# A change to a kernel

A Trainium2 kernel in raw Bass. Each change is traced through the code before it is run; then its result is given, and at the end why.

## The inputs

From the reference program:

~~~python
D_MODEL = 1024
BATCH = 1
SEQ = 128
DEPTH = 4
DEC_BATCH = 1
DEC_SEQ = 256
PAST_LEN = 128
GRID_W = 64
N_MIXERS = 3
N_ATTN_LAYERS = (DEPTH + 2) // 3
N_CONV_LAYERS = (DEPTH + 1) // 3
N_HGRN_LAYERS = DEPTH // 3
N_MOD = 9
N_NORMS = 6
D_FF = 2816
FFN_RES = 0.5
ATTN_HEADS = 16
ATTN_KV_HEADS = 4
ATTN_GROUPS = ATTN_HEADS // ATTN_KV_HEADS
HEAD_DIM = 64
ATTN_DIM = ATTN_HEADS * HEAD_DIM
WINDOW = 128
BLOCK = 128
ATTN_SCALE = HEAD_DIM ** -0.5
ROPE_BASE = 10000.0
ROPE_PAIRS_PER_AXIS = HEAD_DIM // 4
CONV_WIDTH = 3
HGRN_HEADS = 8
HGRN_DK = 128
HGRN_DV = D_MODEL // HGRN_HEADS
HGRN_FD = HGRN_HEADS * HGRN_DK
CHUNK = 16
EPS = 1e-6
kernel_name = 'hybrid_diffusion_prefix_trunk_step'
_drawn_inputs = setup_inputs
def setup_inputs(seed: int = 0) -> dict:
    key = jax.random.key(seed)
    ks = jax.random.split(key, 24)
    nrm = lambda k, shape, s: jax.random.normal(k, shape, jnp.float32) * s
    D = D_MODEL
    qkv_dim = ATTN_DIM + 2 * ATTN_KV_HEADS * HEAD_DIM
    return {
        'x_prompt': nrm(ks[0], (BATCH, SEQ, D), 1.0),
        'x_sample': nrm(ks[1], (DEC_BATCH, DEC_SEQ, D), 1.0),
        'cache_k': nrm(ks[2], (DEC_BATCH, N_ATTN_LAYERS, PAST_LEN, ATTN_KV_HEADS, HEAD_DIM), 1.0),
        'cache_v': nrm(ks[3], (DEC_BATCH, N_ATTN_LAYERS, PAST_LEN, ATTN_KV_HEADS, HEAD_DIM), 1.0),
        'state_hgrn': nrm(ks[4], (DEC_BATCH, N_HGRN_LAYERS, 2, HGRN_HEADS, HGRN_DK, HGRN_DV), 0.5),
        'c': nrm(ks[5], (DEC_BATCH, D), 1.0),
        'c_ctx': nrm(ks[6], (D,), 1.0),
        'w_ada': nrm(ks[7], (DEPTH, D, N_MOD * D), 0.5 * D ** -0.5),
        'b_ada': nrm(ks[8], (DEPTH, N_MOD * D), 0.01),
        'norm_g': 1.0 + nrm(ks[9], (DEPTH, N_NORMS, D), 0.05),
        'w_ffn_in': nrm(ks[10], (DEPTH, 2, D, 2 * D_FF), D ** -0.5),
        'w_ffn_out': nrm(ks[11], (DEPTH, 2, D_FF, D), D_FF ** -0.5),
        'w_attn_qkv': nrm(ks[12], (N_ATTN_LAYERS, D, qkv_dim), D ** -0.5),
        'w_attn_o': nrm(ks[13], (N_ATTN_LAYERS, ATTN_DIM, D), ATTN_DIM ** -0.5),
        'attn_sink': nrm(ks[14], (N_ATTN_LAYERS, ATTN_HEADS), 1.0),
        'w_conv_in': nrm(ks[15], (N_CONV_LAYERS, D, 3 * D), D ** -0.5),
        'conv_w': nrm(ks[16], (N_CONV_LAYERS, CONV_WIDTH, D), CONV_WIDTH ** -0.5),
        'conv_b': nrm(ks[17], (N_CONV_LAYERS, D), 0.01),
        'w_conv_out': nrm(ks[18], (N_CONV_LAYERS, D, D), D ** -0.5),
        'w_hgrn_in': nrm(ks[19], (N_HGRN_LAYERS, D, 3 * HGRN_FD + 2 * D), D ** -0.5),
        'hgrn_lb': nrm(ks[20], (2, DEPTH, HGRN_FD), 1.0),
        'hgrn_norm_g': 1.0 + nrm(ks[21], (N_HGRN_LAYERS, HGRN_DV), 0.05),
        'w_hgrn_out': nrm(ks[22], (N_HGRN_LAYERS, D, D), D ** -0.5),
    }
def setup_inputs(seed=0):
    import zlib
    import numpy as np
    out = dict(_drawn_inputs(seed))
    spreads = {}
    factors = {'state_hgrn': 8.0, 'attn_sink': 8.0, 'conv_b': 22.205, 'hgrn_norm_g': 17.066}
    for name, (base, spread) in spreads.items():
        noise = np.random.default_rng([zlib.crc32(name.encode()), seed]).standard_normal(out[name].shape)
        drawn = base * np.exp(spread * noise) if base else spread * noise
        out[name] = jnp.asarray(drawn.astype(out[name].dtype))
    for name, factor in factors.items():
        out[name] = (out[name] * factor).astype(out[name].dtype)
    return out
~~~

## The kernel

This version passes the check below. Parts that the changes do not touch are left out, as marked.

~~~python
from contextlib import ExitStack
import numpy as np
import concourse.bass as bass
from concourse import mybir
F32 = mybir.dt.float32
F32R = mybir.dt.float32r
I32 = mybir.dt.int32
U8 = mybir.dt.uint8
ALU = mybir.AluOpType
ACT = mybir.ActivationFunctionType
AX_X = mybir.AxisListType.X
P = 128
D = 1024
DC = D // P
TP, TS = 128, 256
T = TP + TS
NT = T // P
DEPTH = 4
D_FF = 2816
FC = D_FF // P
N_MOD, N_NORMS = 9, 6
HEADS, KVH, HD = 16, 4, 64
EPS = 1e-6
GROUPS = ((0, TP), (TP, T))
GRID_W = 64
WINDOW = 128
HG = 8
HT = 11
SLOT = HT * P
ADA_COLS = 2 * P
ADA_ALL = DEPTH * N_MOD * D // ADA_COLS
ADA_FIRST = 2 * D // ADA_COLS
LEVELS = 7
CREDIT = 4
OUT_KINDS = ("ffn_out", "mix_out")
# ... lines 36 to 65 left out
    for lv in range(5):
# ... lines 67 to 72 left out
    def __init__(self, s, kind, groups, tiles, src, moving, ada):
        self.s, self.kind, self.groups, self.tiles = s, kind, groups, tiles
        self.src, self.moving, self.ada = src, moving, ada
        self.block0 = 0
        self.use0 = [0] * 4
        self.ada0 = 0
def build(nc, ins, outs, n_sub=12):
    W = ins
    sub_kind = ["ffn", "attn", "ffn", "ffn", "conv", "ffn", "ffn", "hgrn", "ffn", "ffn", "attn", "ffn"][:n_sub]
    N_SUB = len(sub_kind)
    def cols_of(w, first):
        v = w.rearrange("(k p) n -> p k n", p=P)
        return lambda i, j: v[:, :, bass.ds(first(i, j), P)]
# ... lines 86 to 135 left out
    def mods_needed(s, which):
        return (s // 3 * N_MOD + (s % 3) * 3 + which + 1) * DC // 2
    def mod_col(s, which):
        return (s // 3 * N_MOD + (s % 3) * 3 + which) * DC
    def norm_col(s, post):
        return (s // 3 * N_NORMS + (s % 3) * 2 + post) * DC
    at = [16544]
    end_of_sbuf = 229344
    def place(name, shape, dt, offset=None):
        size = int(np.prod(shape[1:])) * (1 if dt == U8 else 4)
        size = (size + 31) // 32 * 32
        if offset is None:
            offset = at[0]
            at[0] += size
            assert at[0] <= end_of_sbuf, (name, at[0])
        return nc.alloc_sbuf_tensor_at(name, shape, dt, offset=offset)
    def pool_of(*spans):
        spans = [list(x) for x in spans]
        def put(name, shape, dt=F32):
            size = (int(np.prod(shape[1:])) * (1 if dt == U8 else 4) + 31) // 32 * 32
            for sp in spans:
                if sp[0] + size <= sp[1]:
                    sp[0] += size
                    return place(name, shape, dt, sp[0] - size)
            raise ValueError(name)
        return put
# ... lines 162 to 177 left out
    tmp = place("tmp", [P, 4, T], F32)
# ... lines 179 to 187 left out
    misc = place("misc", [P, 113], F32)
    CW, CB, CC, CX, LB, NG = 0, 24, 32, 40, 48, 112
# ... lines 190 to 196 left out
    psum = [psum_stack.enter_context(nc.psum_tensor(f"bank{n}", [P, 512], F32)) for n in range(8)]
    ADA_ACC, ADA_T, STAT, SPREAD = 4, 5, 6, 7
    sem_stack = ExitStack()
    def sem(name):
        return sem_stack.enter_context(nc.semaphore(name))
# ... lines 202 to 220 left out
    def h2_base(s):
        return FC * sub_kind[:s].count("ffn")
    def stores_until(s):
        return 2 * sub_kind[:s].count("attn")
    def loop(eng, n, body):
        if n == 1:
            body(0)
        elif n > 1:
            with eng.Fori(0, n) as i:
                body(i)
# ... lines 231 to 233 left out
    VEC_ROWS = (128, 128, 32, 128, 64, 113)
    put = pool_of((x_at, x_end))
    yout = put("yout", [P, NT, D])
    TURNS_START, TURNS_END = 6 + DC, 2 * NT
    TURN_V_END = (TURNS_START + TURNS_END) // 2
    TURN_A_END = (TURNS_START + TURNS_END) // 2
    mix_hi_made, o_lo_made = sem("mix_hi_made"), sem("o_lo_made")
    o_hi, o_lo = h2_hi[:, 0:DC, :], h2_hi[:, DC:2 * DC, :]
    span = (x_at + 2 * 4 * DC * T, x_end)
    moving_of = {"h": (h_hi, h_lo), "h2": (h2_hi, h2_lo), "o": (o_hi, o_lo)}
    def mixer_number(s):
        return s // 3
    SEG = (T, P, T)
    SEG_AT = (0, T, T + P)
    KEYS = sum(SEG)
    KT_ALL = KEYS // P
    SCALE = HD ** -0.5
# ... lines 251 to 274 left out
    ROPE = KVH + DC
# ... lines 276 to 281 left out
    STEPS = HEADS + 3
    def attn_number(s):
        return s // 9
    def ada_at_step(s, st):
        n = (st - 2) // 2
        return core_ada0[s] + n if st >= 2 and st % 2 == 0 and n < core_ada[s] else None
# ... lines 288 to 291 left out
    HKIND = {"hgrn_q": 0, "hgrn_ff": 1, "hgrn_fb": 2, "hgrn_g": 3}
    LOW = 5
    PAIRS = HG // 2
    DIRS = 2
# ... lines 296 to 300 left out
    hg_g = put("hg_g", [P, HG, T])
# ... lines 302 to 304 left out
    DECAYS = [2 * T - (2 * T >> lv) - T for lv in range(1, LEVELS + 2)]
# ... lines 306 to 316 left out
    hg_low = [put(f"hg_low{z}", [P, NT, 32]) for z in range(2)]
    hg_mask = put("hg_mask", [P, DIRS, LOW, NT * 32], U8)
    hg_lb = put("hg_lb", [P, 8, DIRS * HG])
    lb_exp = put("lb_exp", [P, DIRS, DEPTH, HG])
    SCORE, HIGH, BYTOKEN, OUT = 0, 2, 4, 6
    def per_slot(name):
        return [sem(f"{name}{z}") for z in range(2)]
    mask_in, lb_step, sig_made = sem("mask_in"), sem("lb_step"), sem("sig_made")
    k_init, vh_made, v_turned, vt_copied = per_slot("k_init"), per_slot("vh_made"), per_slot("v_turned"), per_slot("vt_copied")
    Q_STEPS, K_STEPS, T_STEPS, SCORE_STEPS, LOW_STEPS = 2 + 2 * LEVELS + 2, 1 + 2 * LEVELS, LEVELS + 1, LEVELS + 1, 2 * LOW
    q_step, k_step, t_step, scr_done = per_slot("q_step"), per_slot("k_step"), per_slot("t_step"), per_slot("scr_done")
    diag_copied, low_read, s_copied, x_copied = (
        per_slot("diag_copied"), per_slot("low_read"), per_slot("s_copied"), per_slot("x_copied"))
    kr_turned, kt_copied, st_done, st_copied = (
        per_slot("kr_turned"), per_slot("kt_copied"), per_slot("st_done"), per_slot("st_copied"))
    o_done, o2_made, o_var, var_read, root_made, o_step = (
        per_slot("o_done"), per_slot("o2_made"), per_slot("o_var"), per_slot("var_read"), per_slot("root_made"),
        per_slot("o_step"))
    state_in, state_stored = per_slot("state_in"), per_slot("state_stored")
    def sp_core_start(sp, s):
        if sub_kind[s] == "attn":
            a = attn_number(s)
            sp.wait_ge(block_done, phases[s][0].block0 + CREDIT)
            sp.dma_start(attn_k[:, :], ins["k_attn"]).then_inc(attn_in, 16)
            ck = W["cache_k"][0, a].rearrange("s g d -> s g d")
            sp.dma_start(kc_raw[:, :, 0, :], ck).then_inc(attn_in, 16)
            sp.dma_start(kc_raw[:, :, 1, :], ck).then_inc(attn_in, 16)
            sp.dma_start(vc[:, :], W["cache_v"][0, a].rearrange("s g d -> s (g d)")).then_inc(attn_in, 16)
            sp.dma_start(sink[:, :], W["attn_sink"][a:a + 1, :].to_broadcast([P, HEADS])).then_inc(attn_in, 16)
        elif sub_kind[s] == "hgrn":
            sp_hgrn_start(sp, s)
    def sp_core(sp, s, load_ada, ada_layer):
        if sub_kind[s] == "attn":
            a = attn_number(s)
            sp.wait_ge(attn_turn_copied, 5 * a + 4)
            sp.dma_start(outs["new_k"][0, a].rearrange("s g d -> s (g d)"), k_new[:, :]).then_inc(out_stored, 16)
            sp.dma_start(outs["new_v"][0, a].rearrange("s g d -> s (g d)"), vt[:, 0, :]).then_inc(out_stored, 16)
            for n in range(core_ada0[s], core_ada0[s] + core_ada[s]):
                ada_layer[0] = n // (N_MOD * D // ADA_COLS)
                load_ada(n)
        elif sub_kind[s] == "hgrn":
            sp_hgrn_core(sp, s)
# ... lines 359 to 370 left out
        def turn(bank, sources):
            for q, src in enumerate(sources):
                last = nc.tensor.transpose(psum[bank][:, q * P:(q + 1) * P], src, ident)
            last.then_inc(attn_turned, 1)
# ... lines 375 to 406 left out
        def turn_probs(h):
            n = HEADS * a + h
            pe.wait_ge(p_normed, n + 1)
            if h == 0:
                pe.wait_ge(rope_sin, ROPE * (a + 1))
            else:
                pe.wait_ge(pt_copied_v, n)
                pe.wait_ge(pt_copied_a, n)
            for k in range(KT_ALL):
                last = nc.tensor.transpose(psum[2 + k // 4][:, k % 4 * P:(k % 4 + 1) * P],
                                           pr[:, h % 2, k * P:(k + 1) * P], ident)
            last.then_inc(pt_done, 1)
# ... lines 419 to 447 left out
    def act_mix(act, ph, i, half):
        A = nc.scalar.activation
        ja, jb = 2 * half, 2 * half + 1
        block = ph.block0 + 4 * i
        if ph.kind == "qkv":
            for j in (ja, jb):
                act.wait_ge(block_done, block + j + 1 + CREDIT)
                A(qkv[:, 4 * i + j, :], psum[j][:, 0:T], ACT.Copy).then_inc(bank_free[j], 1)
        elif ph.kind == "conv_z":
            act.wait_ge(block_done, block + ja + 1 + CREDIT)
            act.wait_ge(bank_free[jb], ph.use0[jb] + i + 1)
            A(tmp[:, half, :], psum[ja][:, 0:T], ACT.Copy).then_inc(bank_free[ja], 1)
        elif ph.kind.startswith("hgrn"):
            act_hgrn_mix(act, ph, i, half)
    def act_core(act, s, ada_copy):
        A = nc.scalar.activation
# ... lines 464 to 469 left out
        for n in range(5):
            act.wait_ge(attn_turned, 5 * a + n + 1)
            dst = (vt[:, n, :] if n < NT else k_new[:, :] if n == NT else kc[:, :, :].rearrange("p g s -> p (g s)"))
            A(dst, psum[n % 4][:, 0:(512 if n == 4 else 256)], ACT.Copy).then_inc(attn_turn_copied, 1)
        for g in range(KVH):
            act.wait_ge(k_dup_done, KVH * a + g + 1)
            A(kd[:, g, :], psum[g % 2][:, 0:T], ACT.Copy).then_inc(k_dup_copied, 1)
        for st in range(STEPS + 1):
            ada = ada_at_step(s, st)
            if ada is not None:
                ada_copy(ada)
            if 1 <= st <= HEADS:
                h = st - 1
                act.wait_ge(pt_done, HEADS * a + h + 1)
                if h >= 2:
                    act.wait_ge(pv_done, HEADS * a + h - 1)
                A(pt[:, h % 2, 512:KEYS], psum[3][:, 0:KEYS - 512], ACT.Copy).then_inc(pt_copied_a, 1)
            if st < HEADS:
                h = st
# ... lines 489 to 497 left out
            if st >= 4 and st % 2 == 0:
                c = st // 2 - 2
                act.wait_ge(pv_done, HEADS * a + 2 * c + 2)
                A(o_hi[:, c, :], psum[6 + c % 2][:, 0:T], ACT.Copy).then_inc(mix_hi_made, 1)
    def dve_mix(dve, ph, i, half):
        V = nc.vector
        ja, jb = 2 * half, 2 * half + 1
        block = ph.block0 + 4 * i
        if ph.kind == "conv_z":
            c = 2 * i + half
            dve.wait_ge(bank_free[ja], ph.use0[ja] + i + 2)
            dve.wait_ge(block_done, block + jb + 1 + CREDIT)
            V.tensor_tensor(conv_z[:, c, :], psum[jb][:, 0:T], tmp[:, half, :], ALU.mult).then_inc(bank_free[jb], 1)
            dve.wait_ge(bank_free[jb], ph.use0[jb] + i + 2)
            z, r = conv_z[:, c, :], conv_r[:, c, :]
            def tap(j):
                return misc[:, bass.ds(CW + j * DC + c, 1)]
            V.tensor_scalar(r, z, tap(1), misc[:, bass.ds(CB + c, 1)], ALU.mult, ALU.add).then_inc(conv_step, 1)
            n = 5 * c + 1
            for q, (j, (lo, hi)) in enumerate([(0, g) for g in GROUPS] + [(2, g) for g in GROUPS]):
                dve.wait_ge(conv_step, n + (0 if q == 0 else q - 1))
                dst, src = (slice(lo + 1, hi), slice(lo, hi - 1)) if j == 0 else (slice(lo, hi - 1), slice(lo + 1, hi))
                V.scalar_tensor_tensor(out=conv_r[:, c, dst], in0=conv_z[:, c, src], scalar=tap(j),
                                       in1=conv_r[:, c, dst], op0=ALU.mult, op1=ALU.add).then_inc(conv_step, 1)
        elif ph.kind == "conv_g":
            for j in (ja, jb):
# ... lines 524 to 526 left out
                if j < 2:
                    dve.wait_ge(conv_step, 5 * DC)
                V.tensor_tensor(tmp[:, j, :], psum[j][:, 0:T], conv_r[:, c, :], ALU.mult).then_inc(bank_free[j], 1)
                dve.wait_ge(bank_free[j], ph.use0[j] + i + 2)
                V.tensor_copy(o_hi[:, c, :], tmp[:, j, :]).then_inc(mix_hi_made, 1)
        elif ph.kind.startswith("hgrn"):
            dve_hgrn_mix(dve, ph, i, half)
    def dve_core(dve, s, mod_add):
        V = nc.vector
# ... lines 536 to 541 left out
        for r in range(ROPE):
            n = ROPE * a + r
            dst = kd[:, r, TP:T] if r < KVH else qkv[:, r - KVH, TP:T]
            dve.wait_ge(rope_rot, n + 1)
            V.tensor_tensor(rope_tmp[:, r % 2, :], psum[2 + r % 2][:, 0:TS], sin_t, ALU.mult).then_inc(rope_sin, 1)
            dve.wait_ge(rope_cos, n + 1)
            dve.wait_ge(rope_sin, n + 1)
            V.tensor_tensor(dst, dst, rope_tmp[:, r % 2, :], ALU.add).then_inc(rope_add, 1)
        dve.wait_ge(sink8_made, a + 1)
        for st in range(STEPS + 1):
            if st < HEADS:
# ... lines 553 to 563 left out
                dve.wait_ge(score_read, n + 1)
                V.tensor_scalar(soft[:, h % 2, 3:6], soft[:, h % 2, 0:3], -SCALE, None, ALU.mult).then_inc(neg_made, 1)
            ada = ada_at_step(s, st)
            if 1 <= st <= HEADS:
# ... lines 568 to 588 left out
            if st >= 4 and st % 2 == 0:
                c = st // 2 - 2
                dve.wait_ge(mix_hi_made, DC * mi + c + 1)
                V.tensor_tensor(o_lo[:, c, :], psum[6 + c % 2][:, 0:T], o_hi[:, c, :].bitcast(F32),
                                ALU.subtract).then_inc(o_lo_made, 1)
        dve.wait_ge(out_stored, 16 * stores_until(s + 1))
    def gp_mix(gp, ph, i):
        G = nc.gpsimd
        if ph.kind == "conv_g":
            for j in range(4):
                c = 4 * i + j
                gp.wait_ge(mix_hi_made, DC * mixer_number(ph.s) + c + 1)
                G.tensor_tensor(o_lo[:, c, :], tmp[:, j, :], o_hi[:, c, :].bitcast(F32),
                                ALU.subtract).then_inc(o_lo_made, 1)
    def gp_core(gp, s):
        G = nc.gpsimd
# ... lines 605 to 609 left out
        gp.wait_ge(attn_in, 16 * 5 * (a + 1))
        G.tensor_scalar(sink8[:, :], sink[:, :], 1.0 / SCALE, None, ALU.mult).then_inc(sink8_made, 1)
        for r in range(ROPE):
            gp.wait_ge(rope_rot, ROPE * a + r + 1)
            if r < KVH:
                gp.wait_ge(k_dup_copied, KVH * a + r + 1)
            dst = kd[:, r, TP:T] if r < KVH else qkv[:, r - KVH, TP:T]
            G.tensor_tensor(dst, dst, cos_t, ALU.mult).then_inc(rope_cos, 1)
    def halves(ap, b):
        return ap.rearrange("p (n two b) -> p n two b", two=2, b=b)
    def decay(z, d, h, lv, half):
        b = 1 << lv
        v = hg_f[d][:, h, :] if lv == 0 else hg_t[z][:, d, DECAYS[lv - 1]:DECAYS[lv]]
        return v.rearrange("p (n two) -> p n two", two=2)[:, :, half].unsqueeze(2).to_broadcast([P, T // (2 * b), b])
    def sp_hgrn_start(sp, s):
        sp.wait_ge(block_done, phases[s][0].block0 + CREDIT)
        sp.dma_start(hg_mask[:, :, :, :].rearrange("p d l q -> p (d l q)"), ins["k_masks"]).then_inc(mask_in, 16)
    def sp_hgrn_core(sp, s):
        sp.wait_ge(sig_made, 4 * HG)
        for z in range(2):
            sp.sem_inc(state_stored[z], 16)
        def body(i):
            for z in range(2):
                sp.wait_ge(o_done[z], i + 1)
                sp.dma_start(hg_in[z][:, :, :], W["state_hgrn"][0, 0, :, 2 * i + z].rearrange("e d v -> d e v")
                             ).then_inc(state_in[z], 16)
            for z in range(2):
                sp.wait_ge(st_copied[z], i + 2)
                sp.dma_start(outs["new_state"][0, 0, :, 2 * i + z].rearrange("e d v -> d e v"),
                             hg_out[z][:, :, :]).then_inc(state_stored[z], 16)
        loop(sp, PAIRS, body)
    def pe_hgrn_core(pe, s):
# ... lines 642 to 649 left out
        def blocks32(z, keys, queries, col):
            for t in range(NT):
                for g in range(4):
                    rows = slice(t * P + 32 * g, t * P + 32 * g + 32)
                    last = mm(psum[SCORE + z][32 * g:32 * g + 32, col + 32 * t:col + 32 * t + 32],
                              keys[:, rows], queries[:, rows], start=True, stop=True, tile_position=(0, 32 * g))
            return last
        def level(z, i, lv):
            if lv == 0:
                pe.wait_ge(k_init[z], 2 * i + 2)
            else:
                pe.wait_ge(k_step[z], K_STEPS * i + 1 + 2 * lv)
            pe.wait_ge(q_step[z], Q_STEPS * i + 2 + 2 * lv + 1)
            if lv < LOW:
                if lv == 0:
                    pe.wait_ge(diag_copied[z], i + 1)
                else:
                    pe.wait_ge(low_read[z], LOW_STEPS * i + 2 * lv)
                for d in range(DIRS):
                    last = blocks32(z, hg_kr[z][:, d, :], hg_qp[z][:, d, :], d * NT * 32)
                last.then_inc(scr_done[z], 1)
                return
            if lv == LOW:
                pe.wait_ge(var_read[z], i + 1)
            b = 1 << lv
            for t in range(NT):
                for n in range(P // b):
                    d = n % 2
                    m = n + 1 - 2 * d
                    last = mm(psum[HIGH + z][n * b:(n + 1) * b, t * P + m * b:t * P + (m + 1) * b],
                              hg_kr[z][:, d, t * P + n * b:t * P + (n + 1) * b],
                              hg_qp[z][:, d, t * P + m * b:t * P + (m + 1) * b],
                              start=True, stop=True, tile_position=(0, n * b))
            last.then_inc(scr_done[z], 1)
        def body(i):
# ... lines 685 to 691 left out
            for z in range(2):
                pe.wait_ge(k_step[z], K_STEPS * i + 1)
                pe.wait_ge(vh_made[z], 2 * i + 2)
                pe.wait_ge(x_copied[z], i + 1)
                blocks32(z, hg_ks[z][:, :], hg_qh[z][:, :], 0).then_inc(scr_done[z], 1)
            for lv in range(LEVELS):
                for z in range(2):
                    level(z, i, lv)
            for z in range(2):
                pe.wait_ge(k_step[z], K_STEPS * (i + 1))
                pe.wait_ge(q_step[z], Q_STEPS * (i + 1) - 2 + 1)
                pe.wait_ge(low_read[z], LOW_STEPS * (i + 1))
                for d in range(DIRS):
                    mm(psum[SCORE + z][:, d * P:(d + 1) * P], hg_kr[z][:, d, (1 + d) * P:(2 + d) * P],
                       hg_qp[z][:, d, (2 - d) * P:(3 - d) * P], start=True, stop=True)
                pe.wait_ge(vt_copied[z], i + 1)
                for d in range(DIRS):
                    last = nc.tensor.transpose(psum[BYTOKEN + z][:, d * P:(d + 1) * P], hg_kr[z][:, d, 0:P], ident)
                last.then_inc(kr_turned[z], 1)
            for z in range(2):
                pe.wait_ge(kt_copied[z], i + 1)
# ... lines 713 to 716 left out
            for z in range(2):
                pe.wait_ge(state_in[z], 16 * (i + 1))
                pe.wait_ge(q_step[z], Q_STEPS * (i + 1) + 1)
                pe.wait_ge(s_copied[z], 5 * (i + 1))
                pe.wait_ge(x_copied[z], i + 2)
                pe.wait_ge(o_step[z], 2 * i + 1)
                out = psum[OUT + z]
                mm(out[:, 0:P], hg_vt[z][:, 0, :], hg_s[z][:, 0:P], start=True, stop=True)
# ... lines 725 to 738 left out
    def act_lower_bound(act):
        A = nc.scalar.activation
        act.wait_ge(lb_step, 2)
        A(lb_exp[:, :, :, :], lb_exp[:, :, :, :], ACT.Exp).then_inc(lb_step, 1)
    def act_hgrn_mix(act, ph, i, half):
        A = nc.scalar.activation
        for j in (2 * half, 2 * half + 1):
            act.wait_ge(block_done, ph.block0 + 4 * i + j + 1 + CREDIT)
            if ph.kind == "hgrn_v":
                A(hg_v[:, 4 * i + j, :], psum[j][:, 0:T], ACT.Copy).then_inc(bank_free[j], 1)
            else:
                act.wait_ge(bank_free[j], ph.use0[j] + i + 1)
                A(tmp[:, j, :], psum[j][:, 0:T], ACT.Sigmoid).then_inc(sig_made, 1)
    def act_hgrn_core(act, s):
        A = nc.scalar.activation
# ... lines 754 to 758 left out
            act.wait_ge(bank_free[j], phases[s][-1].use0[j] + 1)
        def body(i):
            for z in range(2):
                act.wait_ge(kr_turned[z], i + 1)
                h = 2 * i + z
                for d in range(DIRS):
                    A(hg_kr[z][:, d, :], hg_f[d][:, h, :], ACT.Identity, bias=ones[:, 0:1],
                      scale=-1.0).then_inc(k_init[z], 1)
                act.wait_ge(v_turned[z], i + 1)
                A(hg_vh[z][:, :], hg_v[:, 2 * i + z, :], ACT.Copy).then_inc(vh_made[z], 1)
                act.wait_ge(o_done[z], i + 1)
                A(hg_qh[z][:, :], hg_q[:, 2 * i + z, :], ACT.Copy).then_inc(vh_made[z], 1)
            for z in range(2):
                act.wait_ge(v_turned[z], i + 2)
                A(hg_vt[z][:, :, :].rearrange("p t v -> p (t v)"), psum[BYTOKEN + z][:, 0:T],
                  ACT.Copy).then_inc(vt_copied[z], 1)
            for z in range(2):
                act.wait_ge(scr_done[z], SCORE_STEPS * i + 1)
                A(hg_low[z][:, :, :].rearrange("p t q -> p (t q)"), psum[SCORE + z][:, 0:NT * 32],
                  ACT.Copy).then_inc(diag_copied[z], 1)
            for z in range(2):
                act.wait_ge(scr_done[z], SCORE_STEPS * i + 1 + LEVELS)
                A(hg_s[z][:, :], psum[HIGH + z][:, 0:T], ACT.Copy).then_inc(s_copied[z], 1)
                act.wait_ge(low_read[z], LOW_STEPS * (i + 1))
                act.wait_ge(s_copied[z], 5 * i + 1)
                for g in range(4):
                    rows = slice(32 * g, 32 * g + 32)
                    A(hg_s[z][rows, :].rearrange("p (t q) -> p t q", t=NT)[:, :, rows], hg_low[z][rows, :, :],
                      ACT.Copy).then_inc(s_copied[z], 1)
            for z in range(2):
                act.wait_ge(kr_turned[z], i + 2)
                A(hg_kt[z][:, :, :].rearrange("p d k -> p (d k)"), psum[BYTOKEN + z][:, 0:2 * P],
                  ACT.Copy).then_inc(kt_copied[z], 1)
                A(hg_x[z][:, :, :].rearrange("p d k -> p (d k)"), psum[SCORE + z][:, 0:2 * P],
                  ACT.Copy).then_inc(x_copied[z], 1)
            for z in range(2):
                act.wait_ge(st_done[z], i + 1)
                act.wait_ge(state_stored[z], 16 * (i + 1))
                A(hg_out[z][:, :, :].rearrange("p d v -> p (d v)"), psum[BYTOKEN + z][:, 0:2 * P],
                  ACT.Copy).then_inc(st_copied[z], 1)
            for z in range(2):
                act.wait_ge(o_done[z], i + 2)
                A(hg_o2[z][:, :], psum[OUT + z][:, 0:T], ACT.Square).then_inc(o2_made[z], 1)
            for z in range(2):
                act.wait_ge(o_step[z], 2 * i + 3)
                act.wait_ge(sig_made, 4 * HG)
                A(o_hi[:, 2 * i + z, :], tmp[:, 2 + z, :], ACT.Copy).then_inc(mix_hi_made, 1)
        loop(act, PAIRS, body)
    def dve_lower_bound(dve):
        V = nc.vector
        row = misc[:, LB:LB + DIRS * DEPTH * HG].rearrange("p (d l c) -> p d l c", d=DIRS, l=DEPTH)
        def cols(n):
            return hg_lb[:, n, :].rearrange("p (d c) -> p d c", d=DIRS)
        MAX, SUM, TOP, LOWER, REST = range(5)
        V.tensor_reduce(cols(MAX), row.rearrange("p d l c -> p d c l"), AX_X, ALU.max).then_inc(lb_step, 1)
        dve.wait_ge(lb_step, 1)
        V.tensor_tensor(lb_exp[:, :, :, :], row, cols(MAX).unsqueeze(2).to_broadcast([P, DIRS, DEPTH, HG]),
                        ALU.subtract).then_inc(lb_step, 1)
        dve.wait_ge(lb_step, 3)
        V.tensor_reduce(cols(SUM), lb_exp[:, :, :, :].rearrange("p d l c -> p d c l"), AX_X,
                        ALU.add).then_inc(lb_step, 1)
        V.tensor_tensor(cols(TOP), lb_exp[:, :, 1, :], lb_exp[:, :, 2, :], ALU.add).then_inc(lb_step, 1)
        dve.wait_ge(lb_step, 5)
        V.reciprocal(hg_lb[:, SUM, :], hg_lb[:, SUM, :]).then_inc(lb_step, 1)
        dve.wait_ge(lb_step, 6)
        V.tensor_tensor(hg_lb[:, LOWER, :], hg_lb[:, TOP, :], hg_lb[:, SUM, :], ALU.mult).then_inc(lb_step, 1)
        dve.wait_ge(lb_step, 7)
        V.tensor_scalar(hg_lb[:, REST, :], hg_lb[:, LOWER, :], -1.0, 1.0, ALU.mult, ALU.add).then_inc(lb_step, 1)
    def dve_hgrn_mix(dve, ph, i, half):
        V = nc.vector
        if ph.kind == "hgrn_v":
            return
        for j in (2 * half, 2 * half + 1):
            c = 4 * i + j
            dve.wait_ge(sig_made, HKIND[ph.kind] * HG + c + 1)
            if ph.kind in ("hgrn_ff", "hgrn_fb"):
                d = HKIND[ph.kind] - 1
                dve.wait_ge(lb_step, 8)
                V.tensor_scalar(hg_f[d][:, c, :], tmp[:, j, :], hg_lb[:, 4, bass.ds(d * HG + c, 1)],
                                hg_lb[:, 3, bass.ds(d * HG + c, 1)], ALU.mult, ALU.add).then_inc(bank_free[j], 1)
            elif ph.kind == "hgrn_q":
                V.scalar_tensor_tensor(out=hg_q[:, c, :], in0=psum[j][:, 0:T], scalar=P ** -0.5, in1=tmp[:, j, :],
                                       op0=ALU.mult, op1=ALU.mult).then_inc(bank_free[j], 1)
            else:
                V.tensor_tensor(hg_g[:, c, :], psum[j][:, 0:T], tmp[:, j, :], ALU.mult).then_inc(bank_free[j], 1)
    def dve_hgrn_core(dve, s):
        V = nc.vector
# ... lines 846 to 853 left out
        def body(i):
            for z in range(2):
                h = 2 * i + z
                dve.wait_ge(o_done[z], i + 1)
                for d in range(DIRS):
                    V.tensor_tensor(hg_qp[z][:, d, :], hg_q[:, h, :], hg_f[d][:, h, :], ALU.mult).then_inc(q_step[z], 1)
            for lv in range(LEVELS):
                for z in range(2):
                    h = 2 * i + z
                    dve.wait_ge(scr_done[z], SCORE_STEPS * i + 2 + lv)
                    dve.wait_ge(q_step[z], Q_STEPS * i + 2 + 2 * lv + 1)
                    if lv > 0:
                        dve.wait_ge(t_step[z], T_STEPS * i + 1 + lv)
                    for d in range(DIRS):
                        if lv == 0 and d == 0:
                            dve.wait_ge(diag_copied[z], i + 1)
                        elif lv < LOW:
                            dve.wait_ge(low_read[z], LOW_STEPS * i + 2 * lv + d)
                        part = halves(hg_qp[z][:, d, :], 1 << lv)[:, :, 1 - d]
                        V.tensor_tensor(part, part, decay(z, d, h, lv, d), ALU.mult).then_inc(q_step[z], 1)
                        if lv < LOW:
                            V.copy_predicated(hg_low[z][:, :, :].rearrange("p t q -> p (t q)"), hg_mask[:, d, lv, :],
                                              psum[SCORE + z][:, d * NT * 32:(d + 1) * NT * 32]).then_inc(low_read[z], 1)
            for z in range(2):
                dve.wait_ge(kr_turned[z], i + 2)
                dve.wait_ge(t_step[z], T_STEPS * (i + 1))
                dve.wait_ge(q_step[z], Q_STEPS * (i + 1) - 2 + 1)
                for d in range(DIRS):
                    far = hg_qp[z][:, d, (2 - d) * P:(3 - d) * P]
                    at = DECAYS[LEVELS - 1] + 1 + d
                    V.tensor_scalar(far, far, hg_t[z][:, d, at:at + 1], None, ALU.mult).then_inc(q_step[z], 1)
            for z in range(2):
                dve.wait_ge(o_var[z], i + 1)
                V.tensor_scalar(hg_r[z][:, :], psum[HIGH + z][:, 0:T], 1.0 / P, EPS, ALU.mult,
                                ALU.add).then_inc(var_read[z], 1)
            for z in range(2):
                h = 2 * i + z
                dve.wait_ge(root_made[z], i + 1)
                V.tensor_tensor(tmp[:, z, :], psum[OUT + z][:, 0:T], hg_r[z][:, :], ALU.mult).then_inc(o_step[z], 1)
                dve.wait_ge(o_step[z], 2 * i + 2)
                dve.wait_ge(o_lo_made, DC * mi + h - 1 + CREDIT)
                V.scalar_tensor_tensor(out=tmp[:, 2 + z, :], in0=tmp[:, z, :], scalar=misc[:, NG:NG + 1],
                                       in1=hg_g[:, h, :], op0=ALU.mult, op1=ALU.mult).then_inc(o_step[z], 1)
        loop(dve, PAIRS, body)
    def gp_hgrn_core(gp, s):
        G = nc.gpsimd
        mi = mixer_number(s)
        half_b = m_half[:, 0:1].to_broadcast([P, T])
        def body(i):
            for z in range(2):
                gp.wait_ge(k_init[z], 2 * i + 2)
                G.tensor_tensor(hg_ks[z][:, :], hg_kr[z][:, 0, :], hg_kr[z][:, 1, :], ALU.add).then_inc(k_step[z], 1)
            for lv in range(LEVELS):
                for z in range(2):
                    if lv == 0:
                        gp.wait_ge(q_step[z], Q_STEPS * i + 1)
                    gp.wait_ge(scr_done[z], SCORE_STEPS * i + 2 + lv)
                    gp.wait_ge(k_step[z], K_STEPS * i + 1 + 2 * lv)
                    h = 2 * i + z
                    if lv == 0:
                        for d in range(DIRS):
                            f = hg_f[d][:, h, :].rearrange("p (n two) -> p n two", two=2)
                            G.tensor_tensor(hg_t[z][:, d, 0:DECAYS[1]], f[:, :, 0], f[:, :, 1],
                                            ALU.mult).then_inc(t_step[z], 1)
                    else:
                        gp.wait_ge(t_step[z], T_STEPS * i + 1 + lv)
                        t = hg_t[z][:, :, DECAYS[lv - 1]:DECAYS[lv]].rearrange("p d (n two) -> p d n two", two=2)
                        G.tensor_tensor(hg_t[z][:, :, DECAYS[lv]:DECAYS[lv + 1]], t[:, :, :, 0], t[:, :, :, 1],
                                        ALU.mult).then_inc(t_step[z], 1)
                    for d in range(DIRS):
                        part = halves(hg_kr[z][:, d, :], 1 << lv)[:, :, d]
                        G.tensor_tensor(part, part, decay(z, d, h, lv, 1 - d), ALU.mult).then_inc(k_step[z], 1)
            for z in range(2):
                gp.wait_ge(var_read[z], i + 2)
                G.tensor_tensor(hg_r[z][:, :], hg_r[z][:, :], half_b, ALU.pow).then_inc(root_made[z], 1)
            for z in range(2):
                gp.wait_ge(mix_hi_made, DC * mi + 2 * i + z + 1)
                h = 2 * i + z
                G.tensor_tensor(o_lo[:, h, :], tmp[:, 2 + z, :], o_hi[:, h, :].bitcast(F32),
                                ALU.subtract).then_inc(o_lo_made, 1)
        loop(gp, PAIRS, body)
# ... lines 935 to 937 left out
    def _(sp):
        def load_block(ph, i, j):
            b = ph.block0 + 4 * i + j
            sp.wait_ge(w_lo_made, b - 3 + CREDIT)
            dst = raw[:, j, 0:ph.tiles * P].rearrange("p (k n) -> p k n", n=P)
            sp.dma_start(dst, ph.src(i, j)).then_inc(raw_landed[j], 16)
        ada_views = [W["w_ada"].rearrange("l (h k p) n -> h p l k n", h=2, p=P)[h] for h in range(2)]
        ADA_PER_LAYER = N_MOD * D // ADA_COLS
        def load_ada(n, first=False):
            for h in range(2):
                if not first:
                    sp.wait_ge(ada_used[h], n)
                sp.dma_start(ada_raw[:, h, :, :], ada_src(n, h)).then_inc(ada_landed[h], 16)
        w_ada_flat = W["w_ada"]
        def ada_src(n, h):
            layer = ada_layer[0]
            col = (n - layer * ADA_PER_LAYER) * ADA_COLS
            v = w_ada_flat[layer, h * (D // 2):(h + 1) * (D // 2), :].rearrange("(k p) n -> p k n", p=P)
            return v[:, :, bass.ds(col, ADA_COLS)]
# ... lines 957 to 959 left out
            def body_at(lo, hi, ada_on, layer):
                ada_layer[0] = layer
                def body(i0):
                    i = i0 + lo
                    for j in range(4):
                        load_block(ph, i, j)
                    if ada_on:
                        load_ada(ph.ada0 + i)
                loop(sp, hi - lo, body)
# ... lines 969 to 1049 left out
        def ada_products(n, first=False):
            for h in range(2):
                pe.wait_ge(ada_landed[h], 16 * (n + 1))
                if h == 0 and not first:
                    pe.wait_ge(ada_copied, n)
                for g in range(4):
                    last = mm(psum[ADA_ACC][32 * g:32 * g + 32, 0:ADA_COLS], cond[:, 4 * h + g, :],
                              ada_raw[:, h, g, :], start=(h == 0), stop=(h == 1), tile_position=(0, 32 * g))
                last.then_inc(ada_used[h], 1)
        def ada_turn(n, first=False):
            pe.wait_ge(ada_copied, n + 1)
            if not first:
                pe.wait_ge(mods_made, n)
            for c in range(2):
                last = mm(psum[ADA_T][:, 2 * c:2 * c + 2], ada_rows[:, c * P:(c + 1) * P], sel,
                          start=True, stop=True)
            last.then_inc(ada_turned, 1)
        def run_phase(ph):
            def body(i):
                if ph.ada:
                    ada_products(ph.ada0 + i)
                block_products(ph, i, 0)
                block_products(ph, i, 1)
                if ph.ada:
                    ada_turn(ph.ada0 + i)
                block_products(ph, i, 2)
                block_products(ph, i, 3)
            loop(pe, ph.groups, body)
        def stats(source, n):
            for t in range(NT):
                last = mm(psum[STAT][:, t:t + 1], source[:, t * P:(t + 1) * P], one_k, start=True, stop=True)
            last.then_inc(stat_done, 1)
        def spread(n):
            pe.wait_ge(diag_made, n + 1)
            mm(psum[SPREAD][:, 0:T], ones[:, :], diag[:, :, :].rearrange("p t q -> p (t q)"),
               start=True, stop=True).then_inc(spread_done, 1)
# ... lines 1086 to 1099 left out
        def turn(n, source, rows):
            bank = n % 4
            if n >= 4:
                pe.wait_ge(turn_copied_v if n % 2 == 0 else turn_copied_a, (n - 4) // 2 + 1)
            for q, src in enumerate(source):
                last = nc.tensor.transpose(psum[bank][:, q * P:q * P + rows], src, base_k[0:rows, 0:rows])
            last.then_inc(turn_done, 1)
# ... lines 1107 to 1132 left out
    def _(act):
        A = nc.scalar.activation
        def split(ph, i, j):
            b = ph.block0 + 4 * i + j
            act.wait_ge(raw_landed[j], 16 * (ph.block0 // 4 + i + 1))
            act.wait_ge(block_done, b - 3 + CREDIT)
            n = ph.tiles * P
            A(w_hi[:, j, 0:n], raw[:, j, 0:n], ACT.Copy).then_inc(w_hi_made, 1)
        def split_next(ph):
            nxt = following[id(ph)]
            if nxt is not None:
                split(nxt, 0, 0)
                split(nxt, 0, 1)
        def ada_copy(n, first=False):
            act.wait_ge(ada_used[1], n + 1)
            if not first:
                act.wait_ge(ada_turned, n)
            A(ada_rows[:, :], psum[ADA_ACC][:, 0:ADA_COLS], ACT.Copy).then_inc(ada_copied, 1)
        def out_tile(ph, m, bank, block):
            act.wait_ge(block_done, block + 1 + CREDIT)
            act.wait_ge(acc_made, DC * ph.s + m + 1)
            for g, (a, b) in enumerate(GROUPS):
                A(og[:, m, a:b], psum[bank][:, a:b], ACT.Identity, scale=g_out[:, m, g:g + 1])
            A(sq[:, bank // 2 % 2 if ph.kind == "ffn_out" else bank % 2, :], psum[bank][:, 0:T],
              ACT.Square).then_inc(sq_out_made, 1)
        def evac(ph, i, half):
            ja, jb = 2 * half, 2 * half + 1
            block = ph.block0 + 4 * i
            if ph.kind == "ffn_in":
                act.wait_ge(block_done, block + ja + 1 + CREDIT)
                act.wait_ge(bank_free[jb], ph.use0[jb] + i + 1)
                A(tmp[:, half, :], psum[ja][:, 0:T], ACT.Silu).then_inc(bank_free[ja], 1)
            elif ph.kind == "ffn_out":
                if half == 0:
# ... lines 1167 to 1176 left out
            def body(i):
                split(ph, i, 2)
                split(ph, i, 3)
                if ph.ada:
                    ada_copy(ph.ada0 + i)
                evac(ph, i, 0)
                split(ph, i + 1, 0)
                split(ph, i + 1, 1)
                evac(ph, i, 1)
# ... lines 1186 to 1194 left out
        def boundary(s):
# ... lines 1196 to 1204 left out
            for c in range(DC):
# ... lines 1206 to 1211 left out
                last.then_inc(hm_made, 1)
        def turn_copy(n, dst, src):
            act.wait_ge(turn_done, n + 1)
            A(dst, src, ACT.Copy).then_inc(turn_copied_a, 1)
        act.sem_inc(sq_out_made, CREDIT)
        for n, dst in ((1, b_cols[:, 128:256]), (3, g_cols[:, 0:128]), (5, misc[:, :])):
            turn_copy(n, dst, psum[n % 4][:, 0:VEC_ROWS[n]])
        act.wait_ge(turn_copied_a, 3)
        act.wait_ge(cond_made, 1)
        A(cond[:, :, 0], misc[:, CX:CX + DC], ACT.Silu).then_inc(cond_made, 1)
        A(cond[:, :, 1], misc[:, CC:CC + DC], ACT.Silu).then_inc(cond_made, 1)
        for c in range(1, DC, 2):
            turn_copy(6 + c, y[:, c, :], psum[(6 + c) % 4][:, 0:T])
# ... lines 1225 to 1239 left out
    def _(dve):
        V = nc.vector
        def split(ph, i, j):
            b = ph.block0 + 4 * i + j
            dve.wait_ge(w_hi_made, b + 1)
            n = ph.tiles * P
            V.tensor_tensor(w_lo[:, j, 0:n], raw[:, j, 0:n], w_hi[:, j, 0:n].bitcast(F32),
                            ALU.subtract).then_inc(w_lo_made, 1)
        def split_next(ph):
            nxt = following[id(ph)]
            if nxt is not None:
                split(nxt, 0, 0)
                split(nxt, 0, 1)
        def mod_add(n):
            dve.wait_ge(ada_turned, n + 1)
            bias = b_cols[:, bass.ds(2 * n, 2)].unsqueeze(2).to_broadcast([P, 2, 2])
            V.tensor_tensor(mod[:, bass.ds(2 * n, 2), :], psum[ADA_T][:, 0:4].rearrange("p (c g) -> p c g", g=2),
                            bias, ALU.add).then_inc(mods_made, 1)
        def evac(ph, i, half):
            ja, jb = 2 * half, 2 * half + 1
            block = ph.block0 + 4 * i
            if ph.kind == "ffn_in":
# ... lines 1262 to 1265 left out
                V.tensor_tensor(tmp[:, 2 + half, :], psum[jb][:, 0:T], tmp[:, half, :],
                                ALU.mult).then_inc(bank_free[jb], 1)
                dve.wait_ge(bank_free[jb], ph.use0[jb] + i + 2)
                V.tensor_copy(h2_hi[:, pair, :], tmp[:, 2 + half, :]).then_inc(h2_hi_made, 1)
# ... lines 1270 to 1272 left out
            def body(i):
                split(ph, i, 2)
                split(ph, i, 3)
                evac(ph, i, 0)
                if ph.ada:
                    mod_add(ph.ada0 + i)
                split(ph, i + 1, 0)
                split(ph, i + 1, 1)
                evac(ph, i, 1)
# ... lines 1282 to 1290 left out
        def rms(n, cols):
            V.tensor_scalar(r_var, cols, EPS, None, ALU.add).then_inc(var_made, 1)
            dve.wait_ge(std_made, n + 1)
            V.tensor_tensor(diag[:, :, :], ident.unsqueeze(1).to_broadcast([P, NT, P]),
                            r_std.unsqueeze(2).to_broadcast([P, NT, P]), ALU.mult).then_inc(diag_made, 1)
# ... lines 1296 to 1300 left out
                def scaled(c):
                    if c >= 4:
                        dve.wait_ge(y_made_v if c % 2 == 0 else y_made_p, 4 * (s - 1) + c // 2 - 1)
                    V.tensor_tensor(tmp[:, c % 4, :], og[:, c, :], psum[SPREAD][:, 0:T],
                                    ALU.mult).then_inc(t_made, 1)
# ... lines 1306 to 1319 left out
            def normed(c):
                if c >= 2:
                    dve.wait_ge(hm_made, DC * s + c - 1)
                V.tensor_tensor(tmp[:, c % 2, :], y[:, c, :], psum[SPREAD][:, 0:T], ALU.mult).then_inc(u_made, 1)
# ... lines 1324 to 1329 left out
        def turn_copy(n, dst, src):
            dve.wait_ge(turn_done, n + 1)
            V.tensor_copy(dst, src).then_inc(turn_copied_v, 1)
# ... lines 1333 to 1339 left out
        for n, dst in ((0, b_cols[:, 0:128]), (2, b_cols[:, 256:288]), (4, g_cols[:, 128:192])):
# ... lines 1341 to 1361 left out
    def _(gp):
        G = nc.gpsimd
# ... lines 1364 to 1382 left out
        def root(n):
            gp.wait_ge(var_made, n + 1)
            G.tensor_tensor(r_std, r_var, m_half, ALU.pow).then_inc(std_made, 1)
# ... lines 1386 to 1399 left out
        def add_squares(ph, m, place):
            gp.wait_ge(sq_out_made, DC * ph.s + m + 1 + CREDIT)
            gp.wait_ge(acc_made, DC * ph.s + m + 2)
            G.tensor_tensor(acc[:, :], acc[:, :], sq[:, place, :], ALU.add).then_inc(acc_made, 1)
# ... lines 1404 to 1440 left out
INPUTS = ["x_prompt", "x_sample", "cache_k", "cache_v", "state_hgrn", "c", "c_ctx", "w_ada", "b_ada", "norm_g",
          "w_ffn_in", "w_ffn_out", "w_attn_qkv", "w_attn_o", "attn_sink", "w_conv_in", "conv_w", "conv_b",
          "w_conv_out", "w_hgrn_in", "hgrn_lb", "hgrn_norm_g", "w_hgrn_out"]
OUTPUTS = [("y_prompt", (1, TP, D)), ("y_sample", (1, TS, D)), ("new_k", (1, 2, TP, KVH, HD)),
           ("new_v", (1, 2, TP, KVH, HD)), ("new_state", (1, 1, 2, HG, P, P))]
def kernel(**inputs):
    import concourse.bacc as bacc
    from concourse.bass_utils import run_bass_kernel_spmd
    nc = bacc.Bacc("TRN2", target_bir_lowering=False, num_devices=1)
    arrays = {name: np.ascontiguousarray(inputs[name]) for name in INPUTS}
    arrays.update(host_constants())
    ins = {name: nc.dram_tensor(name, a.shape, mybir.dt.from_np(a.dtype), kind="ExternalInput").ap()
           for name, a in arrays.items()}
    outs = {name: nc.dram_tensor(name, shape, F32, kind="ExternalOutput").ap() for name, shape in OUTPUTS}
    build(nc, ins, outs)
    results = run_bass_kernel_spmd(nc, [arrays], core_ids=[0]).results[0]
    return tuple(results[name] for name, _ in OUTPUTS)
~~~

## The check

Each version is built for the chip and then run in the instruction-level simulator with its race detector on. The run must end, and the outputs must be finite and agree with the reference within bounds. A version can fail by a data race, a semaphore race, a deadlock, NaN or inf, wrong values, a read of memory that it has not written, or a refusal by the build. The simulator fills memory that was never written with NaN and refuses most reads of bytes that still belong to an earlier tile. The race detector takes semaphore waits and drains, with what follows from them, as order. Queue order serves between TensorE's matmuls and transposes, except in the row-tile case below; on another engine it does not order a compute instruction's write after an earlier compute instruction's read, whatever the distance. It also counts as data races, when nothing orders them, two engines on one PSUM bank and 32-partition quadrant, reads included; two matmuls from different row tiles of one tiling mode into one bank and quadrant; and two Pool instructions in which different Q7 cores both read or both write the same 16 partitions, the cores being counted from each operand's start partition. A wait on an engine's compute instruction covers its earlier compute instructions. Most reads of SBUF or PSUM bytes last written under another tensor's name are refused, padding included.

## Change 1, to the kernel above

~~~diff
--- before.py
+++ after.py
@@ -323,10 +323,10 @@
         return [sem(f"{name}{z}") for z in range(2)]
     mask_in, lb_step, sig_made = sem("mask_in"), sem("lb_step"), sem("sig_made")
     k_init, vh_made, v_turned, vt_copied = per_slot("k_init"), per_slot("vh_made"), per_slot("v_turned"), per_slot("vt_copied")
-    Q_STEPS, K_STEPS, T_STEPS, SCORE_STEPS, LOW_STEPS = 2 + 2 * LEVELS + 2, 1 + 2 * LEVELS, LEVELS + 1, LEVELS + 1, 2 * LOW
+    Q_AT = [2 + 2 * lv + 2 * min(lv, LOW) for lv in range(LEVELS + 1)]
+    Q_STEPS, K_STEPS, T_STEPS, SCORE_STEPS = Q_AT[LEVELS] + 2, 1 + 2 * LEVELS, LEVELS + 1, LEVELS + 1
     q_step, k_step, t_step, scr_done = per_slot("q_step"), per_slot("k_step"), per_slot("t_step"), per_slot("scr_done")
-    diag_copied, low_read, s_copied, x_copied = (
-        per_slot("diag_copied"), per_slot("low_read"), per_slot("s_copied"), per_slot("x_copied"))
+    diag_copied, s_copied, x_copied = per_slot("diag_copied"), per_slot("s_copied"), per_slot("x_copied")
     kr_turned, kt_copied, st_done, st_copied = (
         per_slot("kr_turned"), per_slot("kt_copied"), per_slot("st_done"), per_slot("st_copied"))
     o_done, o2_made, o_var, var_read, root_made, o_step = (
@@ -659,12 +659,10 @@
                 pe.wait_ge(k_init[z], 2 * i + 2)
             else:
                 pe.wait_ge(k_step[z], K_STEPS * i + 1 + 2 * lv)
-            pe.wait_ge(q_step[z], Q_STEPS * i + 2 + 2 * lv + 1)
+            pe.wait_ge(q_step[z], Q_STEPS * i + Q_AT[lv] + 1)
             if lv < LOW:
                 if lv == 0:
                     pe.wait_ge(diag_copied[z], i + 1)
-                else:
-                    pe.wait_ge(low_read[z], LOW_STEPS * i + 2 * lv)
                 for d in range(DIRS):
                     last = blocks32(z, hg_kr[z][:, d, :], hg_qp[z][:, d, :], d * NT * 32)
                 last.then_inc(scr_done[z], 1)
@@ -699,8 +697,7 @@
                     level(z, i, lv)
             for z in range(2):
                 pe.wait_ge(k_step[z], K_STEPS * (i + 1))
-                pe.wait_ge(q_step[z], Q_STEPS * (i + 1) - 2 + 1)
-                pe.wait_ge(low_read[z], LOW_STEPS * (i + 1))
+                pe.wait_ge(q_step[z], Q_STEPS * i + Q_AT[LEVELS] + 1)
                 for d in range(DIRS):
                     mm(psum[SCORE + z][:, d * P:(d + 1) * P], hg_kr[z][:, d, (1 + d) * P:(2 + d) * P],
                        hg_qp[z][:, d, (2 - d) * P:(3 - d) * P], start=True, stop=True)
@@ -765,6 +762,7 @@
                     A(hg_kr[z][:, d, :], hg_f[d][:, h, :], ACT.Identity, bias=ones[:, 0:1],
                       scale=-1.0).then_inc(k_init[z], 1)
                 act.wait_ge(v_turned[z], i + 1)
+                act.wait_ge(o_step[z], 2 * i + 1)
                 A(hg_vh[z][:, :], hg_v[:, 2 * i + z, :], ACT.Copy).then_inc(vh_made[z], 1)
                 act.wait_ge(o_done[z], i + 1)
                 A(hg_qh[z][:, :], hg_q[:, 2 * i + z, :], ACT.Copy).then_inc(vh_made[z], 1)
@@ -779,7 +777,7 @@
             for z in range(2):
                 act.wait_ge(scr_done[z], SCORE_STEPS * i + 1 + LEVELS)
                 A(hg_s[z][:, :], psum[HIGH + z][:, 0:T], ACT.Copy).then_inc(s_copied[z], 1)
-                act.wait_ge(low_read[z], LOW_STEPS * (i + 1))
+                act.wait_ge(q_step[z], Q_STEPS * i + Q_AT[LOW] + 1)
                 act.wait_ge(s_copied[z], 5 * i + 1)
                 for g in range(4):
                     rows = slice(32 * g, 32 * g + 32)
@@ -799,10 +797,6 @@
             for z in range(2):
                 act.wait_ge(o_done[z], i + 2)
                 A(hg_o2[z][:, :], psum[OUT + z][:, 0:T], ACT.Square).then_inc(o2_made[z], 1)
-            for z in range(2):
-                act.wait_ge(o_step[z], 2 * i + 3)
-                act.wait_ge(sig_made, 4 * HG)
-                A(o_hi[:, 2 * i + z, :], tmp[:, 2 + z, :], ACT.Copy).then_inc(mix_hi_made, 1)
         loop(act, PAIRS, body)
     def dve_lower_bound(dve):
         V = nc.vector
@@ -861,23 +855,23 @@
                 for z in range(2):
                     h = 2 * i + z
                     dve.wait_ge(scr_done[z], SCORE_STEPS * i + 2 + lv)
-                    dve.wait_ge(q_step[z], Q_STEPS * i + 2 + 2 * lv + 1)
+                    dve.wait_ge(q_step[z], Q_STEPS * i + Q_AT[lv] + 1)
                     if lv > 0:
                         dve.wait_ge(t_step[z], T_STEPS * i + 1 + lv)
                     for d in range(DIRS):
                         if lv == 0 and d == 0:
                             dve.wait_ge(diag_copied[z], i + 1)
-                        elif lv < LOW:
-                            dve.wait_ge(low_read[z], LOW_STEPS * i + 2 * lv + d)
+                        elif d == 1 and lv < LOW:
+                            dve.wait_ge(q_step[z], Q_STEPS * i + Q_AT[lv] + 2 + 1)
                         part = halves(hg_qp[z][:, d, :], 1 << lv)[:, :, 1 - d]
                         V.tensor_tensor(part, part, decay(z, d, h, lv, d), ALU.mult).then_inc(q_step[z], 1)
                         if lv < LOW:
                             V.copy_predicated(hg_low[z][:, :, :].rearrange("p t q -> p (t q)"), hg_mask[:, d, lv, :],
-                                              psum[SCORE + z][:, d * NT * 32:(d + 1) * NT * 32]).then_inc(low_read[z], 1)
+                                              psum[SCORE + z][:, d * NT * 32:(d + 1) * NT * 32]).then_inc(q_step[z], 1)
             for z in range(2):
                 dve.wait_ge(kr_turned[z], i + 2)
                 dve.wait_ge(t_step[z], T_STEPS * (i + 1))
-                dve.wait_ge(q_step[z], Q_STEPS * (i + 1) - 2 + 1)
+                dve.wait_ge(q_step[z], Q_STEPS * i + Q_AT[LEVELS] + 1)
                 for d in range(DIRS):
                     far = hg_qp[z][:, d, (2 - d) * P:(3 - d) * P]
                     at = DECAYS[LEVELS - 1] + 1 + d
@@ -892,8 +886,9 @@
                 V.tensor_tensor(tmp[:, z, :], psum[OUT + z][:, 0:T], hg_r[z][:, :], ALU.mult).then_inc(o_step[z], 1)
                 dve.wait_ge(o_step[z], 2 * i + 2)
                 dve.wait_ge(o_lo_made, DC * mi + h - 1 + CREDIT)
-                V.scalar_tensor_tensor(out=tmp[:, 2 + z, :], in0=tmp[:, z, :], scalar=misc[:, NG:NG + 1],
-                                       in1=hg_g[:, h, :], op0=ALU.mult, op1=ALU.mult).then_inc(o_step[z], 1)
+                for dst, made in ((tmp[:, 2 + z, :], o_step[z]), (o_hi[:, h, :], mix_hi_made)):
+                    V.scalar_tensor_tensor(out=dst, in0=tmp[:, z, :], scalar=misc[:, NG:NG + 1],
+                                           in1=hg_g[:, h, :], op0=ALU.mult, op1=ALU.mult).then_inc(made, 1)
         loop(dve, PAIRS, body)
     def gp_hgrn_core(gp, s):
         G = nc.gpsimd
~~~

### Trace

1. The hunks, in order.
 - Constants: `Q_AT` is added, `Q_STEPS` is redefined, and `LOW_STEPS` and the `low_read` semaphores go.
 - `level` on PE: the `q_step` target becomes `Q_AT[lv]`, and the `low_read` wait goes.
 - PE after the levels: the `q_step` target changes and a `low_read` wait goes (banks SCORE 0 and 1).
 - ACT head of `body`: a wait on `o_step[z]` is added before `hg_vh`.
 - ACT before the `hg_low` to `hg_s` copies: `low_read` becomes `q_step`.
 - ACT tail: the copy `tmp[2+z]` to `o_hi`, with its waits on `o_step` and `sig_made`, is removed.
 - DVE levels: waits are renumbered, and `copy_predicated` now increments `q_step`.
 - DVE tail: a second `scalar_tensor_tensor` writes `o_hi` and increments `mix_hi_made`.

2. Arithmetic of `Q_AT[lv] = 2 + 2*lv + 2*min(lv, 5)`. For lv 0 to 7 this gives 2, 6, 10, 14, 18, 22, 24, 26, so `Q_STEPS` is 28. DVE's increments per pair are 2 for the initial `hg_qp`, 4 for each of five low levels (product, predicated copy, for both d), 2 for each of levels 5 and 6, and 2 for `far`. That sums to 2+20+4+2 = 28. The `+1` in each target is the credit that `gp.wait_ge(q_step[z], Q_STEPS * i + 1)` also presumes. Pair 0 starts at 1 and ends at 29, pair 1 ends at 57, pair 3 at 113. The unchanged `Q_STEPS * (i + 1) + 1` on PE before the output product still means all of the pair.

3. Is the low-level chain on DVE still ordered? At lv 0, d 0, the waits are `scr_done`, `q_step` 3 and `diag_copied`. The product brings `q_step` to 4 and the copy to 5. At d 1 the target is `Q_AT[0]+2+1` = 5, so the first predicated write of `hg_low` has finished before the second. The second product and copy give 6 and 7. At lv 1, d 0 the top wait is 6+1 = 7, which covers both copies of level 0. At lv 4 the top is 19 and d 1 waits for 21; afterwards the value is 23 = `Q_AT[5]+1`. Levels 5 and 6 never touch `hg_low`. All increments come from DVE, whose queue the Trainium skill calls strict FIFO, so no threshold can be reached by a different instruction.

4. Can PE overwrite SCORE while DVE still reads it? At level 1 PE waits for `q_step` 7, both copies of level 0 included. At level 4 it waits for 19. After the levels the target is 27, which lies after the last SCORE read at 23. At level 0, `diag_copied` covers ACT's read and `x_copied` the previous pair's. Those are the facts the removed waits carried, so bank 0 or 1 never sees two engines at once.

5. ACT's composition of `hg_s` reads `hg_low` after `Q_AT[LOW]+1` = 23, pair 1 after 51. This is exactly the count after the last predicated write. It cannot hang: DVE reaches 23 on `scr_done` for level 4, `t_step` and `diag_copied`, all issued before that ACT point.

6. The removed ACT tail waited on `o_step[z]` at `2*i + 3`. Does anything later on ACT lean on it? In pair i+1 the new wait is `2*(i+1)+1`, the same number, and pair 0 asks for 1, the credit that PE's `2*i + 1` also uses. It stands before `hg_vh[z]` and `hg_qh[z]`, but after the two `hg_kr[z]` writes. For those, `kr_turned` covers PE's transposes, and PE had waited for the full `k_step`, so Pool's use is finished too. In addition ACT waited `o_done[z]` at i+2 before `Square`. Whether some of these slot tensors share bytes lies in the left-out lines 306 to 316 and is not settled here; under their printed names the order stands.

7. Pool formerly learned of `o_step` through ACT's `k_init`. Now `hg_ks` may begin earlier relative to DVE? Pool's own body ends with `mix_hi_made` waits for both heads, which DVE raises after its `o_step` instructions, so Pool in pair i+1 is still behind DVE's tail of pair i.

8. The new DVE write to `o_hi[:, h, :]`. Old readers of `h2_hi` include PE (ffn of s=6) and Pool. DVE has by then waited on `scr_done` from PE and `t_step` from Pool, both in the hgrn core, and these cover earlier instructions there. Earlier ACT writes from attention were consumed long before. Operands are SBUF at partition 0, with one `[P, 1]` scalar; conv already writes `o_hi` from DVE with `tensor_copy`, so a rounding float32r output on VectorE is in use.

9. Counting `mix_hi_made`: mi = 2, so hgrn starts at 16 beyond any credit. Pair 0 gives 17 and 18; Pool waits `16 + 0 + 0 + 1` = 17, then 18. Pair 3 gives 23 and 24. Pool reads both `o_hi` and `tmp[2+z]` after this single wait; the `tmp` instruction is the earlier one on DVE, so the wait covers it. ACT no longer increments here, and the last attention's ACT increments follow later, after the output projection, whose waits are in left-out `block_products`.

10. Is `tmp[2+z]` overwritten too early? For h = 2 the DVE target is `16+2-1+4` = 21, less credit 4 = 17 stores, thus head 0 is through Pool. For h = 3 it is head 1. For h = 7, count 22 includes head 5. ACT no longer reads `tmp` here. The first overwrite of sigmoid data follows DVE's own `sig_made` waits.

11. The new instruction reads `tmp[:, z, :]` after the `o_step` increment. Pair i+1 rewrites that slice, and `o_step`, which PE waits for, no longer covers this last read. Does queue order have to serve? No: between them DVE issues `hg_qp` products and waits `q_step` at `Q_STEPS*(i+1)+2+1` for its own later instructions, which covers all earlier DVE work. With `hg_g` the last read is gated for later users by `mix_hi_made` and Pool's `o_lo_made`.

12. Could a cycle form? ACT's pair i+1 needs DVE's `o_step` of pair i, which needs `o_var`, `root_made` and Pool's store of the previous same-slot head. Pool's store needs only `mix_hi_made` of DVE's pair i-1. No edge points back to ACT's next pair. Semaphore peaks (113) are small.

13. Weighing: counts agree at first, middle and last trips, and values are unchanged since the same expression feeds both outputs. The riskiest new access is the late read of `tmp[:, z, :]` by the `o_hi` instruction; `dve.wait_ge(q_step[z], Q_STEPS * i + Q_AT[lv] + 1)` closes it. The remaining doubt is aliasing in unseen placements. The forecast is that the version passes.

Verdict before the run: it passes the check (chance of passing: 85 in 100).

### Result

The version passed the check.

## Why change 1 passed

A near version failed with a data race:

~~~text
RaceCondition: Single-core race (core 0)
WRITE(hg_vh0_113) without proper synchronization with prior op WRITE(hg_vh0_113) which is Activation instruction #1168, but this WRITE is only synchronized with Activation instructions through #1164.
Prior Instruction I-11241 : ACT Activation out=[dt.float32@hg_vh0_113_set:[[384, 128], [1, 384]]] in=[dt.float32@hg_v_97_set:R[Activation_tmp_11239][[3072, 128], [1, 384]], 0, 1, 0] func=ActivationFunctionType.Copy  update:S[vh_made0]++1
[cut]
~~~

From that version to this one:

~~~diff
--- before.py
+++ after.py
@@ -763,4 +763,5 @@
                       scale=-1.0).then_inc(k_init[z], 1)
                 act.wait_ge(v_turned[z], i + 1)
+                act.wait_ge(o_step[z], 2 * i + 1)
                 A(hg_vh[z][:, :], hg_v[:, 2 * i + z, :], ACT.Copy).then_inc(vh_made[z], 1)
                 act.wait_ge(o_done[z], i + 1)
~~~

The weak place is ACT's slot reuse in the next pair. The removed tail held `act.wait_ge(o_step[z], 2 * i + 3)`, which made ACT wait, at the end of each pair, for DVE's `o_step` of that pair. DVE reaches it after `o_var` from PE and `root_made` from Pool. Likely `o_var` depends on ACT's `o2_made`; PE's part is left out. Such a chain reaches back past ACT's `hg_vh` write, and past DVE's own `hg_r` write of the same bytes.

The passing version puts `act.wait_ge(o_step[z], 2 * i + 1)` directly before that write. In pair i+1 it asks for 2*i+3, the removed number. The near version lacks only this line. Its message names two writes of `hg_vh0_113`: the later is synchronized with ACT through #1164, while the earlier is #1168.

The deciding rule: two writes by different engines to the same bytes, here ACT's `hg_vh[z]` for the next pair and DVE's `hg_r[z]` (the same tensor, set in the left-out lines), need a semaphore path.

ACT's own two writes have a path in the printed lines: PE waits `vh_made`, and ACT waits `o_done` at `i + 2` before `Square`. The message does not concern that path: #1164 is ACT's `Square` for z = 0, which is as far as DVE knows ACT through `o_var[0]` when it writes `hg_r[0]`. The near version was not run on a chip.

The `q_step` renumbering holds: 2 + 20 + 4 + 2 = 28 per pair.

The trace in hindsight. The forecast was right. Step 6 decided it for the added wait: 2*(i+1)+1 equals the removed 2*i+3. It did not name the hazard that the near run shows, ACT's `hg_vh` write for the next pair against DVE's `hg_r` write of the same bytes. Steps 2 to 5 recount correctly (7, 23, 27, 51, 113). Step 13 ranked the late read of `tmp[:, z, :]` above this one. Step 6 left slot aliasing open and step 9 left `block_products` open; the pass reports no fault from either.

To carry over. When a change removes a block at the end of a loop body, check whether its waits also ordered that engine's writes of the next trip behind other engines' use of the same bytes, also under another name, here ACT's `hg_vh` behind DVE's and Pool's `hg_r`.
